# A change to a kernel

A Trainium2 kernel in raw Bass. Each change is traced through the code before it is run; then its result is given, and at the end why.

## The inputs

From the reference program:

~~~python
D_MODEL = 1024
BATCH = 1
SEQ = 256
DEPTH = 2
HEAD_DIM = 64
SWA_Q_HEADS = 8
SWA_KV_HEADS = 2
SWA_G = SWA_Q_HEADS // SWA_KV_HEADS
DSA_Q_HEADS = 8
DSA_KV_HEADS = 1
DSA_G = DSA_Q_HEADS // DSA_KV_HEADS
IDX_HEADS = 8
IDX_DIM = 32
TOPK_MAX = 256
WINDOW = 128
BLOCK = 128
ROPE_THETA = 10000.0
PLE_DIM = 256
MIX_WIDTH = (SWA_Q_HEADS + DSA_Q_HEADS) * HEAD_DIM
D_FF = -(-(8 * D_MODEL) // (3 * 256)) * 256
DN_ALPHA = (2 * DEPTH) ** 0.25
DN_BETA = (8 * DEPTH) ** -0.25
LN_EPS = 1e-5
NEG = -1e30
IN_SIZES = (SWA_Q_HEADS * HEAD_DIM, SWA_KV_HEADS * HEAD_DIM, SWA_KV_HEADS * HEAD_DIM,
            DSA_Q_HEADS * HEAD_DIM, DSA_KV_HEADS * HEAD_DIM, DSA_KV_HEADS * HEAD_DIM,
            IDX_HEADS * IDX_DIM, IDX_DIM, IDX_HEADS)
IN_COLS = sum(IN_SIZES)
MEM_LEN = 256
MLA_HEADS = 8
MLA_NOPE = 64
MLA_ROPE = 32
MLA_V = 64
MLA_Q_RANK = 384
MLA_KV_RANK = 256
ROPE_BASE = 10000.0
NSA_HEADS = 8
NSA_KV_HEADS = 2
NSA_GROUP = NSA_HEADS // NSA_KV_HEADS
NSA_DH = 64
def setup_inputs(seed=0):
    out = dict(first_inputs(seed))
    for name, value in second_inputs(seed + 1).items():
        if name != "x":
            out[name + "_2"] = value
    return out
def setup_inputs(seed=0):
    import zlib
    import numpy as np
    out = dict(_drawn_inputs(seed))
    spreads = {}
    factors = {'attn_sinks': 8.0,
     'idx_k_g': 7.342,
     'idx_k_b': 8.0,
     'ln_in_g_2': 2.711,
     'ln_mem_g_2': 8.0,
     'ln_mem_b_2': 5.586,
     'mla_cq_g_2': 8.0,
     'mla_ckv_g_2': 8.0,
     'nsa_pe_k_2': 8.0,
     'nsa_w1_k_2': 3.11,
     'nsa_b1_k_2': 8.0,
     'nsa_w2_k_2': 3.294,
     'nsa_pe_v_2': 8.0,
     'nsa_b1_v_2': 8.0,
     'ffn_conv_b_2': 6.466}
    for name, (base, spread) in spreads.items():
        noise = np.random.default_rng([zlib.crc32(name.encode()), seed]).standard_normal(out[name].shape)
        drawn = base * np.exp(spread * noise) if base else spread * noise
        out[name] = __import__('jax').numpy.asarray(drawn.astype(out[name].dtype))
    for name, factor in factors.items():
        out[name] = (out[name] * factor).astype(out[name].dtype)
    return out
~~~

## The kernel

This version passes the check below. Parts that the changes do not touch are left out, as marked.

~~~python
from contextlib import ExitStack
import math
import numpy as np
import concourse.bass as bass
from concourse import mybir
F32 = mybir.dt.float32
F32R = mybir.dt.float32r
I32 = mybir.dt.int32
ALU = mybir.AluOpType
ACT = mybir.ActivationFunctionType
AX = mybir.AxisListType
P = 128
S = 256
NT = S // P
D = 1024
KD = D // P
L = 2
TC = 256
FF = 2816
FS = FF // TC
H = 8
DH = 64
LN_EPS = 1e-5
RMS_EPS = 1e-6
ALPHA = (2 * L) ** 0.25
MASKED = -1e31
NEG = -1e30
TAKEN = -3e38
TOPK = min(256, S // 4)
LOWEST = -3.4e38
QA, KA, VA, QB, KB, VB, QI, KI, WI, IN1 = 0, 512, 640, 768, 1280, 1344, 1408, 1664, 1696, 1704
IN1_GROUPS = ((KB, IN1), (QB, KB), (QA, 512), (512, QB))
CQ, CKV, KR, NQ, KC, KSL, VSL, KWN, VWN, GL, IN2 = 0, 384, 640, 672, 1184, 1440, 1568, 1696, 1824, 1952, 1976
IN2_GROUPS = ((0, 512), (512, 1024), (1024, 1536), (1536, IN2))
QR, KVR = 384, 256
XR = 2 * NT
NC = 15
MD = 96
KVW = 160
SLOTS1 = (1, 2, 3, 5, 7, 9)
SLOTS2 = (1, 3, 5, 9, 11, 13)
FIRST_HALF = {(1, 0): 0, (1, 1): 6, (2, 0): 14, (2, 1): 24}
BORDER_HALF = 12
HI_STEPS = {1: (6, 8, 9), 2: (10, 12, 13)}
LO_STEPS = {1: (7, 9, 10), 2: (11, 13, 14)}
XQ_HALF = (20, 30)
FFN_HALF = (22, None)
CMP_STEPS = (0, 1, 4)
LAG_STEP = 6
NL = 5
NW = 3
SWA, DSA, SLC, WIN, MLA = "swa", "dsa", "slc", "win", "mla"
def constants():
    i = np.arange(P)[:, None]
    j = np.arange(S)[None, :]
    diag = (j - P) > i
    causal = np.where(diag, MASKED, 0.0)
    band = np.where(diag | ((j < P) & (j <= i)), MASKED, 0.0)
    slope = 2.0 ** -np.arange(1, H + 1)
    dist = P + i - j
    alibi = np.where(dist[:, None, :] < 0, MASKED, -slope[None, :, None] * dist[:, None, :] * DH ** 0.5)
    t = np.arange(NT)[None, :, None, None] * P + i[:, :, None, None]
    end = np.arange(NC + 1)[None, None, None, :] * 16 + 31
    ok = (end <= t) & (end < NC * 16 + 31)
    cmp = np.where(ok, -slope[None, None, :, None] * (t - end), NEG)
    valid = (np.arange(NT)[None, :] * P + i >= 31).astype(np.float64)
    inv = (10000.0 ** -(np.arange(32) / 32)).astype(np.float32)
    ang = (np.arange(S, dtype=np.float32)[:, None] * inv[None, ::2]).astype(np.float32)
    ang = ang.reshape(NT, P, 16).transpose(1, 0, 2).reshape(P, NT * 16)
    out = {
        "ident": np.eye(P), "causal": causal, "band": band, "alibi": alibi.reshape(P, H * S),
        "cmpbias": cmp.reshape(P, NT * H * (NC + 1)), "valid": valid,
        "inv": np.broadcast_to(inv, (P, 32)), "mcos": np.cos(ang), "msin": np.sin(ang),
    }
    return {k: np.ascontiguousarray(v, dtype=np.float32) for k, v in out.items()}
def down_steps(s):
    if s == FS:
        return [FS - 2, FS - 1]
    return [s - 1] if 1 <= s < LAG_STEP else [s - 2] if s > LAG_STEP else []
def plan_tiles(w):
    tiles = []
    geo = {}
    def rows(a):
        return a.rearrange("(k p) n -> p k n", p=P)
    def by_groups(block, name, l, a, groups):
        q = 0
        for g, (c0, c1) in enumerate(groups):
            pieces = 2 if c1 - c0 > TC else 1
# ... lines 89 to 104 left out
            for j in down_steps(s):
                d(j)
    def memory_tile(n):
        lm, k = n // 16, n // 2 % 8
        tiles.append(((2, "kv", lm, k), rows(w["xa_wkv_2"][lm])[:, :, k * TC:(k + 1) * TC]))
    def memory_tiles(block, l):
        for n in range(FIRST_HALF[block, l], FIRST_HALF[block, l] + len(SLOTS1), 2):
            memory_tile(n)
    for l in range(L):
        tiles.append(((1, "pp", l, 0), rows(w["w_pp"][l])))
        by_groups(1, "in", l, rows(w["w_in"][l]), IN1_GROUPS)
        memory_tiles(1, l)
        by_groups(1, "o", l, rows(w["w_o"][l]), halves)
        by_groups(1, "pg", l, rows(w["w_pg"][l]), halves)
        gu = rows(w["w_gu"][l])
        ffn(1, l, gu[:, :, 0:FF], gu[:, :, FF:2 * FF], rows(w["w_down"][l]))
    memory_tile(BORDER_HALF)
    for l in range(L):
        by_groups(2, "in", l, rows(w["w_in_2"][l]), IN2_GROUPS)
        for k in range(2):
            tiles.append(((2, "uq", l, k), rows(w["mla_w_uq_2"][l])[:, :, k * 384:(k + 1) * 384]))
        tiles.append(((2, "ukv", l, 0), rows(w["mla_w_ukv_2"][l])))
        tiles.append(((2, "w1", l, 0), rows(w["nsa_w1_k_2"][l])))
        tiles.append(((2, "w1", l, 1), rows(w["nsa_w1_v_2"][l])))
        memory_tiles(2, l)
        by_groups(2, "out", l, rows(w["w_out_2"][l]), halves)
        memory_tile(XQ_HALF[l])
        for k in range(4):
            tiles.append(((2, "xq", l, k), rows(w["xa_wq_2"][l])[:, :, k * TC:(k + 1) * TC]))
        by_groups(2, "xo", l, rows(w["xa_wo_2"][l]), halves)
        if FFN_HALF[l] is not None:
            memory_tile(FFN_HALF[l])
        up = rows(w["ffn_w_up_2"][l])
        ffn(2, l, up[:, :, FF:2 * FF], up[:, :, 0:FF], rows(w["ffn_w_down_2"][l]))
    return tiles, {key: c for c, (key, _) in enumerate(tiles)}, geo
def plan_extra(ti):
    extra = {}
    for l in range(L):
        extra[ti[(1, "pg", l, 0)]] = ti[(1, "o", l, 3)]
        extra[ti[(2, "xq", l, 0)]] = ti[(2, "out", l, 3)]
        extra[ti[(2, "g", l, 0)]] = ti[(2, "xo", l, 3)]
    extra[ti[(1, "in", 1, 0)]] = ti[(1, "g", 0, FS - 1)]
    extra[ti[(2, "in", 0, 0)]] = ti[(1, "g", 1, FS - 1)]
    extra[ti[(2, "in", 1, 0)]] = ti[(2, "g", 0, FS - 1)]
    return extra
def plan_between(ti):
    behind = {(2, "in", 0, 2): BORDER_HALF}
    for l in range(L):
        behind[(2, "xq", l, 1)] = XQ_HALF[l]
        if FFN_HALF[l] is not None:
            behind[(2, "u", l, 0)] = FFN_HALF[l]
    return {ti[key]: ti[(2, "kv", n // 16, n // 2 % 8)] for key, n in behind.items()}
def passes(n, head, tail):
    both = [(q, t) for q in range(head, n - tail) for t in range(NT)]
    return ([(q, t) for t in range(NT) for q in range(head)] + both +
            [(q, t) for t in range(NT) for q in range(n - tail, n)])
def plan_units():
    units = []
    for l in range(L):
        units += [(1, l, kind, t) for kind in (SWA, DSA) for t in range(NT)]
    for l in range(L):
        units += [(2, l, MLA, t) for t in range(NT)] + [(2, l, kind, t) for t in range(NT) for kind in (SLC, WIN)]
    chunk0, m = [], 0
    for _, _, _, t in units:
        for _ in range(2):
            chunk0.append(m)
            m += t + 1
    chunk0.append(m)
    return units, chunk0
def mix_part(kind, t):
    return (0 if kind in (SWA, MLA) else 2) + t
def mix0(block, l):
    return 4 * (L * (block - 1) + l)
def build(nc, w, c, out):
    tiles, ti, geo = plan_tiles(w)
    extra = plan_extra(ti)
    n_tiles = len(tiles)
    between = plan_between(ti)
    order = []
    for i in range(n_tiles):
        if i not in between.values():
            order += [i, between[i]] if i in between else [i]
    ring = [i for i in order if i not in extra]
    seq = {i: q for q, i in enumerate(ring)}
    extra_use = {i: e for e, i in enumerate(sorted(extra))}
# ... lines 190 to 194 left out
    for i in halved:
        here = [e for e in extra if extra[e] == i]
        split_order += here + [i] if here and tiles[here[0]][0][1] == "in" else [i] + here
    rank = {i: q for q, i in enumerate(split_order)}
    load_order = []
    for i in order:
        load_order += [e for e in extra if extra[e] == i and tiles[e][0][1] == "in"]
        if i not in extra or tiles[i][0][1] != "in":
            load_order.append(i)
    def raw_room(i):
        return ring[seq[i] - NL] + 1 if seq[i] >= NL else 0
    def hi_room(i):
        if i in extra:
            return hi_room(extra[i])
        return split_ring[split_seq[i] - NW] + 1 if split_seq[i] >= NW else 0
    slots = {1: SLOTS1, 2: SLOTS2}
    units, chunk0 = plan_units()
    def memory_slot(block, l, step):
        if step not in slots[block]:
            return None
        return FIRST_HALF[block, l] + slots[block].index(step)
    def memory_key(block, l, q):
        n = FIRST_HALF[block, l] + 2 * q
        return 2, "kv", n // 16, n // 2 % 8
    def unit0(block, l):
        return next(u for u, x in enumerate(units) if x[0] == block and x[1] == l)
    with ExitStack() as ctx:
        def sb(name, shape, dt=F32):
            return ctx.enter_context(nc.sbuf_tensor(name, [P] + shape, dt))
        def sem(name):
            return ctx.enter_context(nc.semaphore(name))
        with nc.sbuf_tensor("raw", [P, NL, 2048], F32) as raw:
            pass
        wlo = sb("wlo", [NL, 2048], F32R)
        whi = sb("whi", [NW, 2048], F32R)
        xtok = sb("xtok", [NT, D])
        with nc.sbuf_tensor("sy", [P, 2, 2048], F32) as sy:
            pass
        ext = sb("ext", [2, 2048], F32R)
        xboth = sb("xboth", [2, KD, S], F32R)
        xhi, xlo = xboth[:, 0], xboth[:, 1]
        gb = sb("gb", [2, D])
        r1 = sb("r1", [4096])
        r2 = sb("r2", [4608])
        with nc.sbuf_tensor("r3r", [P, 4096], F32R) as r3r:
            pass
        r3 = sb("r3", [4096])
        rt = sb("rt", [2048])
        pt = sb("pt", [4, 512])
        plo = sb("plo", [512], F32R)
        with nc.sbuf_tensor("cblocks", [P, 2560], F32) as cblocks:
            pass
        rr = sb("rr", [2560], F32R)
        ident = sb("ident", [P])
        causal = sb("causal", [S])
        band = sb("band", [S])
        inv = sb("inv", [32])
        pos_i = sb("pos_i", [NT], I32)
        pos_f = sb("pos_f", [NT])
        cos64 = sb("cos64", [NT, 64])
        sin64 = sb("sin64", [NT, 64])
        cos32 = sb("cos32", [NT, 32])
        sin32 = sb("sin32", [NT, 32])
        pcol = sb("pcol", [5, P])
        stats = sb("stats", [NT, 4, 6])
        meanvar = sb("meanvar", [NT, 2])
        vare = sb("vare", [4])
        rstd = sb("rstd", [4])
        mhalf = sb("mhalf", [4])
        ones = sb("ones", [P])
        sinkb = sb("sinkb", [L, H])
        ikg = sb("ikg", [L, 2, 32])
        wi_s = sb("wi_s", [NT, H])
        top8 = sb("top8", [8])
        mx = sb("mx", [2, H])
        nmx = sb("nmx", [2, H])
        den = sb("den", [2, H])
        rden = sb("rden", [2, H])
        esink = sb("esink", [2, 2, H])
        memT = sb("memT", [KD, S])
        xraw = sb("xraw", [2048])
        cmpbias = sb("cmpbias", [NT, H * 16])
        valid = sb("valid", [NT])
        mcos = sb("mcos", [NT, 16])
        msin = sb("msin", [NT, 16])
        w2s = sb("w2s", [L, 2, DH])
        hcmp = sb("hcmp", [2, 2 * NC])
        hrow = sb("hrow", [2, P])
        kct = sb("kct", [16])
        vbd = sb("vbd", [2, 4 * DH])
        krope = sb("krope", [NT, 32])
        gates = sb("gates", [NT, 3 * H])
        varc = sb("varc", [4])
        rstdc = sb("rstdc", [4])
        cmx = sb("cmx", [NT * H])
        cden = sb("cden", [NT * H])
        coef = sb("coef", [NT * H])
        xmx = sb("xmx", [4, NT])
        xden = sb("xden", [4, NT])
        psw = ctx.enter_context(nc.psum_tensor("psw", [P, 4, 512], F32))
        psa = ctx.enter_context(nc.psum_tensor("psa", [P, 4, 512], F32))
        tile_loaded = [sem(f"tile_loaded{i}") for i in range(NL)]
        extra_loaded = sem("extra_loaded")
        mem_turned = sem("mem_turned")
        mem_ready = sem("mem_ready")
        hi_ready = sem("hi_ready")
        lo_ready = sem("lo_ready")
        tile_done = sem("tile_done")
        ident_loaded = sem("ident_loaded")
        angles_loaded = sem("angles_loaded")
        consts_loaded = sem("consts_loaded")
        params_loaded = sem("params_loaded")
        x_loaded = [sem(f"x_loaded{t}") for t in range(NT)]
        p_loaded = sem("p_loaded")
        gb_loaded = sem("gb_loaded")
        ones_ready = sem("ones_ready")
        gb_spread = sem("gb_spread")
        gb_ready = sem("gb_ready")
# ... lines 313 to 371 left out
        kvm_ready = sem("kvm_ready")
        km_roped = sem("km_roped")
        mla_turned = sem("mla_turned")
        mla_ready = sem("mla_ready")
        cmp_x = sem("cmp_x")
        cmp_out = sem("cmp_out")
        cmp_h_turned = sem("cmp_h_turned")
        cmp_gelu = sem("cmp_gelu")
        cmp_kv = sem("cmp_kv")
        cmp_kv_ready = sem("cmp_kv_ready")
        cmp_scores = sem("cmp_scores")
        cmp_shifted = sem("cmp_shifted")
        cmp_exp = sem("cmp_exp")
        cmp_turned = sem("cmp_turned")
        cmp_pT = sem("cmp_pT")
        cmp_scaled = sem("cmp_scaled")
        kv_part = sem("kv_part")
        kv_staged = sem("kv_staged")
        kv_stored = [sem(f"kv_stored{i}") for i in range(2)]
        kv_loaded = sem("kv_loaded")
        xq_ready = sem("xq_ready")
        xs_done = sem("xs_done")
        xmax_done = sem("xmax_done")
        xo_joined = sem("xo_joined")
        xexp_done = sem("xexp_done")
        xp_ready = sem("xp_ready")
        xp_turned = sem("xp_turned")
        xpT_ready = sem("xpT_ready")
        low_out = sem("low_out")
        ffn_summed = sem("ffn_summed")
        conv_first = sem("conv_first")
        conv_done = sem("conv_done")
        prow = r3[:, 0:5 * P].rearrange("p (j c) -> p j c", j=5)
        gb_row = r1[0:1, 0:2 * D].rearrange("p (i d) -> p i d", i=2)
        angs = r3[:, 1024:1024 + 6 * NT * 32].rearrange("p (j c) -> p j c", j=6)
        iscore = r3[:, 13 * S:13 * S + NT * S].rearrange("p (t k) -> p t k", t=NT)
        dmask = r2[:, NT * 13 * P:NT * 13 * P + NT * S].rearrange("p (t k) -> p t k", t=NT)
        memory = xraw[:].rearrange("p (t d) -> p t d", t=NT)
        gb2 = r3[:, 0:2 * D].rearrange("p (i d) -> p i d", i=2)
        soft = sy[:].rearrange("p b (h k) -> p b h k", h=H)
        proj1 = r1[:, 0:NT * IN1].rearrange("p (t c) -> p t c", t=NT)
        roped = r2[:, 0:NT * 13 * P].rearrange("p (t c) -> p t c", t=NT)
        headT = r3[:, 0:13 * S].rearrange("p (b s) -> p b s", b=13)
        relu = sy[:, 1, :].rearrange("p (h k) -> p h k", h=H)
        ple = rt[:].rearrange("p (t d) -> p t d", t=NT)
        ptok = pt[:, 0, :].rearrange("p (t d) -> p t d", t=NT)
        pT = [cblocks[:, 2048:2560].rearrange("p (k s) -> p k s", k=2), r3[:, 0:512].rearrange("p (k s) -> p k s", k=2)]
        between_stage = pt[:, 3, :].rearrange("p (b c) -> p b c", b=2)
        stage = [r1[:, 3584:4096].rearrange("p (b c) -> p b c", b=2), gb[:, 1, 512:1024].rearrange("p (b c) -> p b c", b=2)]
        hid_parts = [(rr[:, 512 * b:512 * b + 512], rr[:, 1024 + 512 * b:1024 + 512 * b + 512]) for b in range(2)]
        hid_parts += [(rr[:, 2048:2560], plo[:])]
        def hidden(s):
            return hid_parts[s % 3]
        alibi = rt[:].rearrange("p (h k) -> p h k", h=H)
        proj2 = r1[:, 0:NT * IN2].rearrange("p (t c) -> p t c", t=NT)
        qm = r2[:, 0:NT * H * MD].rearrange("p (t c) -> p t c", t=NT)
        kvm = r2[:, 2048:2048 + NT * H * KVW].rearrange("p (t h c) -> p t h c", t=NT, h=H)
        ctmp = r3[:, 0:5 * S].rearrange("p (k s) -> p k s", k=5)
        mqT = r3[:, 0:H * S].rearrange("p (h s) -> p h s", h=H)
        mkT = r3[:, H * S:2 * H * S].rearrange("p (h s) -> p h s", h=H)
        nsaT = gb[:].rearrange("p a b -> p (a b)")[:, 0:6 * S].rearrange("p (b s) -> p b s", b=6)
        cT_hi = rr[:, 0:5 * S].rearrange("p (k s) -> p k s", k=5)
        cT_lo = rr[:, 5 * S:10 * S].rearrange("p (k s) -> p k s", k=5)
        kdup = sy[:, 0, 0:1024].rearrange("p (t q e d) -> p t q e d", t=NT, q=4, e=2)
        nqp = sy[:, 1, 0:1024].rearrange("p (t c) -> p t c", t=NT)
        mtmp = sy[:, 0, 1024:2048].rearrange("p (i c) -> p i c", i=4)
        pcmp = cblocks[:, 2048:2560].rearrange("p (t h n) -> p t h n", t=NT, h=H)
        cx = pt[:, 1:3, :].rearrange("p a b -> p (a b)").rearrange("p (q s) -> p q s", q=4)
        scmp = cblocks[:, 512:512 + NT * H * 16].rearrange("p (t c) -> p t c", t=NT)
        pcT = cblocks[:, 0:512].rearrange("p (j q) -> p j q", j=4)
        cf = [cblocks[:, 1000 * i:1000 * i + 16 * 2 * NC].rearrange("p (j g n) -> p j g n", j=16, g=2) for i in range(2)]
        xkT = r1[:, 0:2048].rearrange("p (k s) -> p k s", k=KD)
        xvt = r1[:, 2048:4096].rearrange("p (t d) -> p t d", t=NT)
        xqT = r3[:, 0:2048].rearrange("p (k s) -> p k s", k=KD)
        xsoft = sy[:, 0, :].rearrange("p (t h k) -> p t h k", t=NT, h=4)
        hidf = r1[:, 0:512]
        conv_a = r1[:, 1536:2560].rearrange("p (b c s) -> p b c s", b=2, c=2)
        conv_g = r1[:, 2560:3584].rearrange("p (b c s) -> p b c s", b=2, c=2)
        gsum = r2[:, 0:512]
        usum = r2[:, 512:1024]
        low_part = r2[:, 1024:2048].rearrange("p (i c s) -> p i c s", i=2, c=2)
        gact = r1[:, 512:1536].rearrange("p (b c) -> p b c", b=2)
        egate = r1[:, 1536:3584].rearrange("p (b c) -> p b c", b=4)
        def place(buf, i):
            if i in extra:
                return {"raw": xraw[:], "lo": ext[:, 1, :], "hi": ext[:, 0, :]}[buf]
            return {"raw": raw[:, seq[i] % NL, :], "lo": wlo[:, seq[i] % NL, :], "hi": whi[:, hseq.get(i, 0) % NW, :]}[buf]
        def tile_flat(buf, i):
            ap = tiles[i][1]
            return place(buf, i)[:, 0:ap.shape[1] * ap.shape[2]]
        def tile_view(buf, i):
            return tile_flat(buf, i).rearrange("p (k c) -> p k c", k=tiles[i][1].shape[1])
        def loaded(i):
            if i in extra:
                return extra_loaded, 16 * (extra_use[i] + 1)
            return tile_loaded[seq[i] % NL], 16 * (seq[i] // NL + 1)
        def bank2(ps, b):
            return ps[:, b, :].rearrange("p (t c) -> p t c", t=2)
        def token_bank(g, t):
            return psw[:, 2 * t + g % 2, :]
        def turned_bank(t, b):
            return psa[:, 2 * t + b, :].rearrange("p (k s) -> p k s", k=4)
        def bc(ap, n):
            return ap.unsqueeze(1).broadcast_to([P, n, ap.shape[1]])
        def bci(ap, n):
            return ap.unsqueeze(2).broadcast_to([P, ap.shape[1], n])
        norms = {}
        def add_norm(key, g, b, place=gb):
            norms[key] = dict(n=len(norms) - (block_two in norms), g=g, b=b, place=place,
                              loads=sum("g" in x for x in norms.values()) + 1)
        block_two = (2, "in", 0)
        add_norm((1, "in", 0), w["ln_in_g"], w["ln_in_b"])
        norms[(2, "mem", 0)] = dict(n=1, place=None)
        for l in range(L):
            add_norm((1, "1", l), w["ln1_g"][l], w["ln1_b"][l])
            add_norm((1, "2", l), w["ln2_g"][l], w["ln2_b"][l])
        add_norm(block_two, w["ln_in_g_2"], w["ln_in_b_2"], gb2)
        norms[block_two]["n"] = norms[(1, "2", L - 1)]["n"]
        for l in range(L):
            add_norm((2, "1", l), w["ln1_g_2"][l], w["ln1_b_2"][l])
            add_norm((2, "2", l), w["ln2_g_2"][l], w["ln2_b_2"][l])
            add_norm((2, "3", l), w["ln3_g_2"][l], w["ln3_b_2"][l])
        gb_before = {}
        for l in range(L):
            gb_before[ti[(1, "in", l, 6)]] = (1, "1", l)
            gb_before[ti[(1, "g", l, 2)]] = (1, "2", l)
            gb_before[between[ti[(2, "xq", l, 1)]]] = (2, "1", l)
            gb_before[ti[(2, "xo", l, 1)]] = (2, "2", l)
# ... lines 500 to 509 left out
        for l in range(L):
            part_list += [(1, "in", l, g) for g in range(4)]
            part_list += [(1, name, l, g) for name in ("o", "pg") for g in range(2)]
            part_list += [(1, "d", l, h) for h in range(3)]
        for l in range(L):
            part_list += [(2, "in", l, g) for g in range(4)]
            part_list += [(2, name, l, g) for name in ("out", "xo") for g in range(2)]
# ... lines 517 to 555 left out
        block = ctx.enter_context(nc.Block())
        @block.sync
        def _(sp):
# ... lines 559 to 572 left out
            for i in load_order:
# ... lines 574 to 580 left out
                elif key[1] == "xo" and key[3] == 0:
# ... lines 582 to 591 left out
                if i in extra:
                    if extra_use[i]:
                        sp.wait_ge(tile_done, max(e for e in extra if e < i) + 1)
                    else:
                        sp.wait_ge(mem_turned, 4)
                elif i not in extra and raw_room(i):
# ... lines 598 to 605 left out
                sp.dma_start(tile_view("raw", i), tiles[i][1]).then_inc(loaded(i)[0], 16)
                if i == 3:
                    for t in range(NT):
                        sp.dma_start(memory[:, t, :], w["mem_2"][0, t * P:(t + 1) * P, :]).then_inc(mem_loaded, 16)
# ... lines 610 to 620 left out
        def _(pe):
            def take(key):
                pe.wait_ge(lo_ready, rank[ti[key]] + 1)
                return tile_view("hi", ti[key]), tile_view("lo", ti[key])
# ... lines 625 to 666 left out
            def by_features(key, bank, ah, al, ready=None):
# ... lines 668 to 693 left out
            def by_features_by_token(keys, ready, read, turns):
                views = [bank.rearrange("p (i s) -> p i s", i=2) for bank in (psw[:, b, :] for b in range(4))]
                for i, key in enumerate(keys):
                    pe.wait_ge(hi_ready, rank[ti[key]] + 1)
                    wh = tile_view("hi", ti[key])
# ... lines 699 to 733 left out
            def memory_half(n, out=psa[:, 3, 0:TC]):
                key, half = (2, "kv", n // 16, n // 2 % 8), n % 2
                pe.wait_ge(*loaded(ti[key]))
                weight, piece = tile_view("raw", ti[key]), slice(half * P, (half + 1) * P)
# ... lines 738 to 867 left out
            for l in range(L):
# ... lines 869 to 871 left out
                weight = tile_view("raw", ti[(1, "pp", l, 0)])
# ... lines 873 to 904 left out
                def memory_turns():
                    if l == 0:
                        norm_turns((2, "mem", 0), 0, memory)
                        pe.wait_ge(params_ready, 1)
                        norm_turns((2, "mem", 0), 1, memory)
# ... lines 910 to 950 left out
                token_stage(1, "pg", l, 4, (1, "1", l), 3, 0, before={(2, 0): lambda: norm_turns((1, "1", l), 1)})
# ... lines 952 to 960 left out
            for l in range(L):
# ... lines 962 to 1028 left out
                for i in range(2):
# ... lines 1030 to 1032 left out
                    w1 = tile_view("raw", ti[key])
# ... lines 1034 to 1107 left out
                def cross_query(h):
                    by_features((2, "xq", l, h), bank2(psw, h), xhi, xlo, (2, "1", l) if h == 0 else None)
# ... lines 1110 to 1146 left out
                token_stage(2, "xo", l, 4, (2, "xa", l), 0, 3, lambda g, t: None,
# ... lines 1148 to 1153 left out
        def _(act):
            nxt = [0]
            def split(i):
                act.wait_ge(*loaded(i))
                if i not in extra and hi_room(i):
                    act.wait_ge(tile_done, hi_room(i))
                nc.scalar.activation(tile_flat("hi", i), tile_flat("raw", i), ACT.Copy).then_inc(hi_ready, 1)
            def serve(key):
                while nxt[0] < len(split_order) and hi_room(split_order[nxt[0]]) <= ti[key] + 1:
                    split(split_order[nxt[0]])
                    nxt[0] += 1
            def serve_extra(key):
                while nxt[0] <= rank[ti[key]]:
                    split(split_order[nxt[0]])
                    nxt[0] += 1
            def turned_hi(key, t, hi=xhi):
                for b in range(2):
                    act.wait_ge(act_turned, 4 * turn[key] + 2 * t + b + 1)
                    nc.scalar.activation(hi[:, 4 * b:4 * b + 4, t * P:(t + 1) * P], turned_bank(t, b),
# ... lines 1173 to 1193 left out
            def around_norm(block, name, l, norm_key, by_features, extra_key, halves=None):
# ... lines 1195 to 1203 left out
                if by_features:
# ... lines 1205 to 1280 left out
            for l in range(L):
                x_in = (1, "in", 0) if l == 0 else (1, "2", l - 1)
                for t in range(NT):
# ... lines 1284 to 1290 left out
                    if t == 0 and l == 0:
                        split(2)
                        nxt[0] = 2
# ... lines 1294 to 1341 left out
                around_norm(1, "o", l, (1, "1", l), False, (1, "pg", l, 0))
# ... lines 1343 to 1345 left out
                evict(1, "pg", l, 4, 3, gate_exp_out, {(1, 0): lambda: turned_hi((1, "1", l), 1)})
# ... lines 1347 to 1363 left out
            for l in range(L):
# ... lines 1365 to 1436 left out
                around_norm(2, "out", l, (2, "1", l), True, (2, "xq", l, 0), XQ_HALF[l])
# ... lines 1438 to 1449 left out
                for h in range(4):
                    act.wait_ge(tile_done, ti[(2, "xq", l, h)] + 1)
                    nc.scalar.activation(xqT[:, 2 * h:2 * h + 2, :], bank2(psw, h), ACT.Copy).then_inc(xq_ready, 1)
                    serve((2, "xq", l, h))
# ... lines 1454 to 1461 left out
                around_norm(2, "xo", l, (2, "2", l), True, (2, "g", l, 0), FFN_HALF[l])
                for s in range(FS + 1):
                    f = FS * (L + l) + s
                    if s < FS:
                        for i, (name, buf, whole, ch0) in enumerate((("g", conv_g, gsum, 22 + 2 * s),
# ... lines 1467 to 1471 left out
                            for ch in range(2):
                                cc = ch0 + ch
                                ins = nc.scalar.activation(buf[:, f % 2, ch, :], whole[:, ch * S:(ch + 1) * S],
# ... lines 1475 to 1497 left out
        def _(dve):
            nxt = [0]
            v = nc.vector
            def split(i):
                dve.wait_ge(hi_ready, rank[i] + 1)
                v.tensor_tensor(tile_flat("lo", i), tile_flat("raw", i), tile_flat("hi", i).bitcast(F32),
                                ALU.subtract).then_inc(lo_ready, 1)
            def serve(key):
                while nxt[0] < len(split_order) and hi_room(split_order[nxt[0]]) <= ti[key] + 1:
                    split(split_order[nxt[0]])
                    nxt[0] += 1
            def serve_extra(key):
                while nxt[0] <= rank[ti[key]]:
                    split(split_order[nxt[0]])
                    nxt[0] += 1
            scaled = [0]
            def norm(key, x, t, signal=True):
# ... lines 1515 to 1523 left out
                v.scalar_tensor_tensor(out=x[:, t, :], in0=x[:, t, :], scalar=meanvar[:, t, 0:1],
                                       in1=nm["place"][:, 0, :], op0=ALU.subtract, op1=ALU.mult)
# ... lines 1526 to 1537 left out
            def turned_lo(key, t, hi=xhi, lo=xlo):
                tok = slice(t * P, (t + 1) * P)
                for b in range(2):
                    dve.wait_ge(act_hi, 4 * turn[key] + 2 * t + b + 1)
                    ks = slice(4 * b, 4 * b + 4)
                    v.tensor_tensor(lo[:, ks, tok], turned_bank(t, b), hi[:, ks, tok].bitcast(F32),
                                    ALU.subtract).then_inc(act_ready, 1)
            def mixed_lo(key):
                for b in range(4):
                    dve.wait_ge(act_hi, 4 * turn[key] + b + 1)
                    ks = slice(2 * b, 2 * b + 2)
                    v.tensor_tensor(xlo[:, ks, :], bank2(psa, b), xhi[:, ks, :].bitcast(F32),
                                    ALU.subtract).then_inc(act_ready, 1)
# ... lines 1551 to 1560 left out
            def attention(block, l, mask, scale, between=lambda step: None):
                first = 2 * unit0(block, l)
                count = 2 * sum(1 for x in units if x[0] == block and x[1] == l)
                for i in range(first, first + count + 3):
                    if i < first + count:
# ... lines 1566 to 1582 left out
                        if kind == SWA:
                            v.tensor_tensor(m, m, hs(sinkb[:, l, :]), ALU.max)
                            dve.drain()
                            v.tensor_tensor(hs(esink[:, u % 2, 0, :]), hs(sinkb[:, l, :]), m, ALU.subtract)
# ... lines 1587 to 1595 left out
                            v.tensor_tensor(dn, dn, hs(esink[:, u % 2, 1, :]), ALU.add)
                            dve.drain()
                        ins = v.reciprocal(rd, dn)
                        if kind in (SLC, WIN):
                            dve.drain()
                            gate = gates[:].rearrange("p t (h b) -> p b t h", b=3)
                            ins = v.tensor_tensor(rd, rd, hs(gate[:, 1 if kind == SLC else 2, t, :]), ALU.mult)
                        ins.then_inc(rden_ready, 1)
                    if i < first + count:
                        between(i - first)
                    if i - 3 >= first and i % 2 == 0:
                        kind, t = units[(i - 3) // 2][2:]
                        if kind != SLC:
                            j = mix_part(kind, t)
                            dve.wait_ge(mix_hi, mix0(block, l) + j + 1)
                            ks, tok = slice(2 * j - 2 * t, 2 * j - 2 * t + 4), slice(t * P, (t + 1) * P)
                            v.tensor_tensor(xlo[:, ks, tok], psa[:, 2, :].rearrange("p (k s) -> p k s", k=4),
                                            xhi[:, ks, tok].bitcast(F32), ALU.subtract).then_inc(mix_ready, 1)
                    if i - first in LO_STEPS[block]:
                        serve(memory_key(block, l, LO_STEPS[block].index(i - first)))
            def residual_norm(block, name, l, norm_key, by_features, extra_key):
                def join(t, half):
                    h = slice(half * 512, (half + 1) * 512)
                    ins = v.scalar_tensor_tensor(out=xtok[:, t, h], in0=xtok[:, t, h], scalar=ALPHA,
                                                 in1=token_bank(half, t), op0=ALU.mult, op1=ALU.add)
                    if name == "xo" and t and half:
                        ins.then_inc(xo_joined, 1)
                    dve.drain()
                    v.bn_stats(stats[:, t, half, :], xtok[:, t, h])
                serve_extra(extra_key)
                serve((block, name, l, 0))
                for half in range(2):
                    dve.wait_ge(part_done, part[(block, name, l, half)])
                    join(0, half)
                norm(norm_key, xtok, 0)
                if not by_features:
                    serve((block, name, l, 1))
                    turned_lo(norm_key, 0)
                dve.wait_ge(tile_done, ti[(block, name, l, 1)] + 1)
                join(1, 0)
                if by_features:
                    turned_lo(norm_key, 0)
                dve.wait_ge(tile_done, ti[(block, name, l, 3)] + 1)
                join(1, 1)
                norm(norm_key, xtok, 1)
                if by_features:
                    turned_lo(norm_key, 1)
                serve((block, name, l, 2))
                if not by_features:
                    turned_lo(norm_key, 1)
                serve((block, name, l, 3))
            def ffn_sum(block, l, s, i):
                dve.wait_ge(low_out, 2 * (FS * (l + L * (block - 1)) + s) + i + 1)
                v.tensor_tensor((gsum, usum)[i].rearrange("p (c s) -> p c s", c=2), psw[:, 2 * i:2 * i + 2, 0:S],
                                low_part[:, i], ALU.add).then_inc(ffn_summed, 1)
            def ffn_norm(block, l, norm_key, join, next_key=None, turn_key=None, early=True):
                key = (block, "d", l, FS - 1)
                def joined(t, half):
                    h = slice(half * 512, (half + 1) * 512)
                    if t and half:
                        dve.wait_ge(tile_done, ti[key] + 1)
                    else:
                        dve.wait_ge(part_done, part[(block, "d", l, 2 * t + half)])
                    join(t, h, psa[:, 2 * t + half, :])
                    dve.drain()
                    v.bn_stats(stats[:, t, half, :], xtok[:, t, h])
                def norms_of(t):
                    norm(norm_key, xtok, t, next_key is None)
                    if next_key is not None:
                        dve.drain()
                        half_stats(xtok, t)
                        norm(next_key, xtok, t)
                joined(0, 0)
                joined(0, 1)
                norms_of(0)
                joined(1, 0)
                if early:
                    turned_lo(turn_key, 0)
                joined(1, 1)
                norms_of(1)
                if turn_key is not None:
                    if not early:
                        turned_lo(turn_key, 0)
# ... lines 1679 to 1734 left out
            nxt[0] = 2
            norm((1, "in", 0), xtok, 1)
            for l in range(L):
                serve((1, "pp", l, 0))
                if l == 0:
# ... lines 1740 to 1742 left out
                    for t in range(NT):
                        half_stats(memory, t)
# ... lines 1745 to 1750 left out
                    for t in range(NT):
                        scaled[0] += 1
                        dve.wait_ge(ln_rstd, scaled[0])
                        for half in range(2):
                            h = slice(half * 512, (half + 1) * 512)
                            v.tensor_scalar(memory[:, t, h], memory[:, t, h], meanvar[:, t, 0:1], rstd[:, t:t + 1],
                                            ALU.subtract, ALU.mult).then_inc(x_ready, 1)
# ... lines 1758 to 1770 left out
                for q in range(7):
                    if q < 6:
                        serve((1, "in", l, q))
                    if q == 1:
# ... lines 1775 to 1787 left out
                        for t in range(NT):
                            v.tensor_scalar(ki[:, t, :], ki[:, t, :], meanvar[:, t, 0:1], rstd[:, t:t + 1],
                                            ALU.subtract, ALU.mult)
# ... lines 1791 to 1851 left out
                residual_norm(1, "o", l, (1, "1", l), False, (1, "pg", l, 0))
                for q in range(4):
                    serve((1, "pg", l, q))
# ... lines 1855 to 1864 left out
                for s in range(FS + 1):
                    f = FS * l + s
                    if s < FS:
# ... lines 1868 to 1879 left out
                        v.tensor_tensor(hl, hidf, hh.bitcast(F32), ALU.subtract).then_inc(hid_ready, 1)
# ... lines 1881 to 1900 left out
            for l in range(L):
                for k in range(8):
                    serve((2, "in", l, k))
                    if k == 3:
# ... lines 1905 to 1926 left out
                        v.tensor_tensor(krope[:, :, 0:16], tm[0], tm[1], ALU.subtract)
# ... lines 1928 to 1930 left out
                    for b in range(3):
# ... lines 1932 to 1935 left out
                        v.tensor_tensor(cT_lo[:, ks, :], ctmp[:, ks, :], cT_hi[:, ks, :].bitcast(F32),
                                        ALU.subtract).then_inc(cT_ready, 1)
# ... lines 1938 to 1951 left out
                v.tensor_tensor(q1, tm[0], tm[1], ALU.subtract)
# ... lines 1953 to 1979 left out
                def compressed(step):
# ... lines 1981 to 1987 left out
                    if step == CMP_STEPS[1]:
# ... lines 1989 to 1998 left out
                        v.tensor_tensor(s3, s3, bci(cmx[:], 16), ALU.subtract).then_inc(cmp_shifted, 1)
# ... lines 2000 to 2017 left out
                residual_norm(2, "out", l, (2, "1", l), True, (2, "xq", l, 0))
# ... lines 2019 to 2029 left out
                serve((2, "xq", l, 0))
                for h in range(4):
                    cross_max(h)
                    if h < 3:
                        serve((2, "xq", l, h + 1))
                    cross_divide(h)
                mixed_lo((2, "xa", l))
                residual_norm(2, "xo", l, (2, "2", l), True, (2, "g", l, 0))
                def taps(l, s, i, buf, whole, ch0):
                    f = FS * (L + l) + s
                    dve.wait_ge(conv_first, 2 * (FS * l + s) + i + 1)
                    for tap, lag in ((1, 1), (0, 2)):
                        for ch in range(2):
                            cc = 44 * tap + ch0 + ch
                            o = buf[:, f % 2, ch, lag:S]
# ... lines 2045 to 2050 left out
                for s in range(FS + 1):
                    f = FS * (L + l) + s
                    if s < FS:
# ... lines 2054 to 2065 left out
                        v.tensor_tensor(hl, hidf, hh.bitcast(F32), ALU.subtract).then_inc(hid_ready, 1)
# ... lines 2067 to 2077 left out
        def _(pool):
            g = nc.gpsimd
            scaled = [0]
            def norm_scale(token_tiles=range(NT)):
                for t in token_tiles:
                    scaled[0] += 1
                    pool.wait_ge(ln_var, scaled[0])
                    g.tensor_tensor(rstd[:, t:t + 1], vare[:, t:t + 1], mhalf[:, t:t + 1],
                                    ALU.pow).then_inc(ln_rstd, 1)
# ... lines 2087 to 2091 left out
                    nk = (units[u][3] + 1) * P
                    x = soft[:, u % 2].rearrange("p (a q) k -> p a q k", a=2)[:, :, 2 * hf:2 * hf + 2, 0:nk]
                    rd = rden[:, u % 2, :].rearrange("p (a q) -> p a q", a=2)[:, :, 2 * hf:2 * hf + 2]
                    pool.wait_ge(rden_ready, i + 1)
                    if nk == P:
                        g.tensor_tensor(x, x, rd.unsqueeze(3).broadcast_to([P, 2, 2, nk]),
                                        ALU.mult).then_inc(prob_ready, 1)
                    else:
                        for b in range(2):
                            g.tensor_tensor(x[:, :, b:b + 1], x[:, :, b:b + 1],
                                            rd[:, :, b:b + 1].unsqueeze(3).broadcast_to([P, 2, 1, nk]),
                                            ALU.mult).then_inc(prob_ready, 1)
            pool.wait_ge(mhalf_ready, 1)
            norm_scale()
            norm_scale()
            pool.wait_ge(tables_ready, 1)
            for l in range(L):
                pool.wait_ge(ki_var, l + 1)
                g.tensor_tensor(rstd[:, 0:NT], vare[:, 0:NT], mhalf[:, 0:NT], ALU.pow).then_inc(ki_rstd, 1)
                t1 = pt[:, 1:3, :].rearrange("p a b -> p (a b)")[:, 0:640].rearrange("p (h d) -> p h d", h=10)
                t2 = pt[:, 2:4, :].rearrange("p a b -> p (a b)")[:, 384:1024].rearrange("p (h d) -> p h d", h=10)
                x = proj1[:, 0, QA:QA + 640].rearrange("p (h d) -> p h d", h=10)
                for h0, h1 in ((0, H), (H, H + 2)):
                    pool.wait_ge(proj_ready, 8 * l + (5 if h0 == 0 else 7))
                    n, hs = h1 - h0, slice(h0, h1)
                    g.tensor_tensor(t1[:, hs], x[:, hs], bc(cos64[:, 0, :], n), ALU.mult)
                    g.tensor_tensor(t2[:, hs, 0:32], x[:, hs, 32:64], bc(sin64[:, 0, 0:32], n), ALU.mult)
                    g.tensor_tensor(t2[:, hs, 32:64], x[:, hs, 0:32], bc(sin64[:, 0, 32:64], n), ALU.mult)
                    pool.drain()
                    if h0 == 0:
                        g.tensor_tensor(roped[:, 0, 0:4 * P].rearrange("p (r a d) -> p a r d", a=2, d=DH),
                                        t1[:, 0:8, :].rearrange("p (a r) d -> p a r d", a=2),
                                        t2[:, 0:8, :].rearrange("p (a r) d -> p a r d", a=2), ALU.add)
                    else:
                        g.tensor_tensor(roped[:, 0, 4 * P:5 * P].rearrange("p (h d) -> p h d", h=2),
                                        t1[:, 8:10, :], t2[:, 8:10, :], ALU.add).then_inc(qka_roped[0], 1)
                attention(1, l)
                norm_scale()
                for t in range(NT):
                    for _ in range(2 if l == L - 1 else 1):
                        norm_scale([t])
            for l in range(L):
                pool.wait_ge(c_var, l + 1)
                g.tensor_tensor(rstdc[:], varc[:], mhalf[:], ALU.pow).then_inc(c_rstd, 1)
                pool.wait_ge(proj2_ready, 8 * l + 6)
                for t in range(NT):
                    ins = g.tensor_copy(nqp[:, t, :].rearrange("p (r g d) -> p g r d", r=4, g=2),
                                        proj2[:, t, NQ:NQ + 512].rearrange("p (g r d) -> p g r d", g=2, r=4))
                ins.then_inc(kd_ready, 1)
                pool.wait_ge(proj2_ready, 8 * l + 6)
                for e in range(2):
                    ins = g.tensor_copy(kdup[:, :, :, e, :],
                                        proj2[:, :, KC:KC + 256].rearrange("p t (q d) -> p t q d", q=4))
                ins.then_inc(kd_ready, 1)
                attention(2, l)
                for _ in range(3):
                    norm_scale()
_NAMES = [
    "x", "p", "positions", "ln_in_g", "ln_in_b", "w_in", "attn_sinks", "idx_k_g", "idx_k_b", "w_o", "ln1_g", "ln1_b",
    "w_gu", "w_down", "w_pg", "w_pp", "ln2_g", "ln2_b", "mem_2", "ln_in_g_2", "ln_in_b_2", "ln_mem_g_2",
    "ln_mem_b_2", "w_in_2", "mla_cq_g_2", "mla_w_uq_2", "mla_ckv_g_2", "mla_w_ukv_2", "nsa_pe_k_2", "nsa_w1_k_2",
    "nsa_b1_k_2", "nsa_w2_k_2", "nsa_pe_v_2", "nsa_w1_v_2", "nsa_b1_v_2", "nsa_w2_v_2", "w_out_2", "ln1_g_2",
    "ln1_b_2", "xa_wq_2", "xa_wkv_2", "xa_wo_2", "ln2_g_2", "ln2_b_2", "ffn_w_up_2", "ffn_conv_w_2",
    "ffn_conv_b_2", "ffn_w_down_2", "ln3_g_2", "ln3_b_2",
]
def kernel(**inputs):
    import concourse.bacc as bacc
    from concourse.bass_utils import run_bass_kernel_spmd
    nc = bacc.Bacc("TRN2", target_bir_lowering=False, num_devices=1, dynamic_dma_scratch_size=1024)
    arrays, w, c = {}, {}, {}
    for name in _NAMES:
        a = np.ascontiguousarray(inputs[name])
        arrays[f"in_{name}"] = a
        w[name] = nc.dram_tensor(f"in_{name}", a.shape, mybir.dt.from_np(a.dtype), kind="ExternalInput").ap()
# ... lines 2166 to 2172 left out
~~~

## The check

Each version is built for the chip and then run in the instruction-level simulator with its race detector on. The run must end, and the outputs must be finite and agree with the reference within bounds. A version can fail by a data race, a semaphore race, a deadlock, NaN or inf, wrong values, a read of memory that it has not written, or a refusal by the build. The simulator fills memory that was never written with NaN and refuses most reads of bytes that still belong to an earlier tile.

## Change 1, to the kernel above

~~~diff
--- before.py
+++ after.py
@@ -47,8 +47,8 @@
 FFN_HALF = (22, None)
 CMP_STEPS = (0, 1, 4)
 LAG_STEP = 6
-NL = 5
-NW = 3
+NL = 6
+NW = 5
 SWA, DSA, SLC, WIN, MLA = "swa", "dsa", "slc", "win", "mla"
 def constants():
     i = np.arange(P)[:, None]
@@ -139,13 +139,6 @@
     return tiles, {key: c for c, (key, _) in enumerate(tiles)}, geo
 def plan_extra(ti):
     extra = {}
-    for l in range(L):
-        extra[ti[(1, "pg", l, 0)]] = ti[(1, "o", l, 3)]
-        extra[ti[(2, "xq", l, 0)]] = ti[(2, "out", l, 3)]
-        extra[ti[(2, "g", l, 0)]] = ti[(2, "xo", l, 3)]
-    extra[ti[(1, "in", 1, 0)]] = ti[(1, "g", 0, FS - 1)]
-    extra[ti[(2, "in", 0, 0)]] = ti[(1, "g", 1, FS - 1)]
-    extra[ti[(2, "in", 1, 0)]] = ti[(2, "g", 0, FS - 1)]
     return extra
 def plan_between(ti):
     behind = {(2, "in", 0, 2): BORDER_HALF}
@@ -230,7 +223,6 @@
         xtok = sb("xtok", [NT, D])
         with nc.sbuf_tensor("sy", [P, 2, 2048], F32) as sy:
             pass
-        ext = sb("ext", [2, 2048], F32R)
         xboth = sb("xboth", [2, KD, S], F32R)
         xhi, xlo = xboth[:, 0], xboth[:, 1]
         gb = sb("gb", [2, D])
@@ -272,7 +264,6 @@
         rden = sb("rden", [2, H])
         esink = sb("esink", [2, 2, H])
         memT = sb("memT", [KD, S])
-        xraw = sb("xraw", [2048])
         cmpbias = sb("cmpbias", [NT, H * 16])
         valid = sb("valid", [NT])
         mcos = sb("mcos", [NT, 16])
@@ -406,7 +397,7 @@
         angs = r3[:, 1024:1024 + 6 * NT * 32].rearrange("p (j c) -> p j c", j=6)
         iscore = r3[:, 13 * S:13 * S + NT * S].rearrange("p (t k) -> p t k", t=NT)
         dmask = r2[:, NT * 13 * P:NT * 13 * P + NT * S].rearrange("p (t k) -> p t k", t=NT)
-        memory = xraw[:].rearrange("p (t d) -> p t d", t=NT)
+        memory = cblocks[:, 0:2048].rearrange("p (t d) -> p t d", t=NT)
         gb2 = r3[:, 0:2 * D].rearrange("p (i d) -> p i d", i=2)
         soft = sy[:].rearrange("p b (h k) -> p b h k", h=H)
         proj1 = r1[:, 0:NT * IN1].rearrange("p (t c) -> p t c", t=NT)
@@ -453,8 +444,6 @@
         gact = r1[:, 512:1536].rearrange("p (b c) -> p b c", b=2)
         egate = r1[:, 1536:3584].rearrange("p (b c) -> p b c", b=4)
         def place(buf, i):
-            if i in extra:
-                return {"raw": xraw[:], "lo": ext[:, 1, :], "hi": ext[:, 0, :]}[buf]
             return {"raw": raw[:, seq[i] % NL, :], "lo": wlo[:, seq[i] % NL, :], "hi": whi[:, hseq.get(i, 0) % NW, :]}[buf]
         def tile_flat(buf, i):
             ap = tiles[i][1]
~~~

### Trace

1. The diff, hunk by hunk.
 - `NL` 5 to 6 and `NW` 3 to 5: slot counts of `raw`/`wlo` and `whi`, and the semaphores `tile_loaded`.
 - `plan_extra` returns `{}`: ring, split order, `extra_loaded`, `mem_turned` wait.
 - `ext` is removed: the line directly after the closed `sy` block.
 - `xraw` is removed.
 - `memory` moves to `cblocks[:, 0:2048]`.
 - `place` loses its extra branch.

2. Space. `raw`/`wlo` grow by 2048·4 = 8192 B per partition and `whi` by 2·8192 = 16384 B. The removals are `ext`, 2·2048·4 = 16384 B, and `xraw`, 8192 B. The net is 0 B if `sy` still costs nothing of its own. The printed total comes to about 226 KB both before and after, against 224 KiB = 229376 B less the 1024 B DMA scratch the code asks for. No refusal follows from the size, and only under the assumption that `sy` shares its bytes.

3. Does an empty `extra` break the plans? `split_order` takes the `[i] + here` form with `here` empty, and `load_order` just appends each `i`. `loaded(i)` always gives `tile_loaded[seq[i] % 6]` with 16·(seq//6+1). In the sync stream `if i in extra` is never taken, so `max(...)` over an empty set is never evaluated. These close.

4. Does `serve_extra` now wait on a tile not yet done? In `residual_norm(1, "o", ...)` it runs before `serve((block, name, l, 0))`, and splits up to (1,"pg",l,0). Taking the split order as o0, o1, o2, o3, pg0, `hi_room(pg0)` is `split_ring[split_seq - 5] + 1`, a tile before o0, already consumed by an earlier stage. With `NW` = 3 this would have asked for o1; 5 avoids that wait. The same count holds for out0..3 then xq0, and xo0..3 then g0. For raw slots, six back from pg0 reaches past the four o tiles to a memory tile before them. The plan of `halved` is in lines left out, so this rests on the printed ranks; no cycle is visible.

5. Does `memory` in `cblocks[0:2048]` meet another writer? The DMA is issued at `i == 3` near the start. `rr` shares `cblocks` and is first used by `hidden(s)` in the first FFN, after attention. `pT[0]` is `cblocks[2048:2560]`, disjoint. `scmp`, `pcT`, `cf` and `cT_hi` belong to block 2. The removed wait `sp.wait_ge(mem_turned, 4)` guarded a reload of `xraw`, which no longer exists. Order against the first FFN follows through the layer's projections and attention on PE. No printed overlap in time is found.

6. What does `sy` share bytes with now? The source has `with nc.sbuf_tensor("sy", [P, 2, 2048], F32) as sy: pass`, then the next `sb(...)`. The language frees a tensor at the end of its context, so the next allocation takes the place. The pattern is confirmed by the pairs `raw`/`wlo` (both NL·2048), `r3r`/`r3` (4096 each) and `cblocks`/`rr` (2560 each): each is followed by a same-sized tensor meant as its alias. Before the change `sy` (4096 words) was followed by `ext` (2·2048 = 4096 words). After it, the following allocation is `xboth = sb("xboth", [2, KD, S], F32R)`, 2·8·256 = 4096 words. So `sy[:, 0]` becomes the bytes of `xhi` and `sy[:, 1]` those of `xlo`.

7. Are `sy` and `xboth` live together? `soft = sy[:]` with `soft[:, u % 2]` holds a unit's probabilities. The Pool stream scales them in place: `x = soft[:, u % 2]...`, `pool.wait_ge(rden_ready, i + 1)`, `g.tensor_tensor(x, x, rd...)`. In the same attention loop DVE writes the mixed output: `if i - 3 >= first and i % 2 == 0`, then `v.tensor_tensor(xlo[:, ks, tok], psa[:, 2, :]..., xhi[:, ks, tok]...)`. These are live together.

8. First trips, block 1, l = 0, `first` = 0. At i = 4, (i−3)//2 = 0 gives unit (SWA, t = 0). `mix_part` is 0, `ks` = 0:4, `tok` = 0:128. So `xlo` words k·256 + 0..127, k = 0..3, are written in `sy[:, 1]`, after ACT wrote the same words of `xhi` in `sy[:, 0]`. Half-unit i = 3 belongs to u = 1 (t = 1, nk = 256), in `soft[:, 1]`, hf = 1: heads 2, 3, 6, 7. Heads 2 and 3 occupy words 512..1023 of `sy[:, 1]`. The overlap is words 512..639 and 768..895.

9. Is there an order between those two? Pool's multiply for i = 3 waits on `rden_ready` ≥ 4, and the DVE write waits on `mix_hi` ≥ `mix0(1, 0) + 0 + 1` = 1, which concerns unit 0's output. The wait on `mix_hi` says nothing about unit 1's multiply or about PE's later read of unit 1's probabilities. The engines run in parallel and are ordered only by semaphores (the Trainium skill, architecture page). On the other half, unit 2 at i = 4 fills `soft[:, 0]`, the words that ACT uses in the same trip for unit 0's `xhi`. The exact lag of `rden_ready` is in lines left out; whichever it is, PE's consumption of unit 1's probabilities has no printed link to the write of `xlo`.

10. Middle and last trips. DSA t = 0 uses j = 2, `ks` = 4:8, again over soft heads 4..7 of units 3 and up. In block 2 `kdup` and `nqp` in `sy` are written by Pool after `proj2_ready`, over `xhi`/`xlo`. `xsoft = sy[:, 0, :]` in cross attention lies on `xhi`, from which `xq` is projected. Even a lucky ordering would leave the mixed activations overwritten by later softmax values, so finite wrong numbers would follow at the output projection.

11. Weighing. Slot counts, split ranks and space hold on the printed lines. The removal of `ext` puts `sy` on `xboth`, and in the first attention two engines write the same words under unrelated semaphores. The race is met during the run, before any output can be compared; wrong values would be the consequence behind it. The forecast is a data race on `sy`/`xboth` in block 1's attention, with wrong values as the runner-up.

Verdict before the run: it fails with a data race (chance of passing: 5 in 100).

### Result

The version read memory that it had not written, or went out of bounds.

~~~text
RuntimeError: Attempt to read data for sbuf tensor xboth (id: 11) accessed memory that's potentially conflicting with
  - sy (line 224, 
~~~

## Trying a fix

Step 6 found this fault: the message reads `xboth` (id 11) over bytes that conflict with `sy`, line 224; the rest is cut. `sy` needs 16384 B of its own; returning one `raw` and one `whi` slot pays, as one `whi` slot frees only 8192 B.

~~~diff
--- before.py
+++ after.py
@@ -48,6 +48,6 @@
 CMP_STEPS = (0, 1, 4)
 LAG_STEP = 6
-NL = 6
-NW = 5
+NL = 5
+NW = 4
 SWA, DSA, SLC, WIN, MLA = "swa", "dsa", "slc", "win", "mla"
 def constants():
@@ -142,9 +142,9 @@
     return extra
 def plan_between(ti):
-    behind = {(2, "in", 0, 2): BORDER_HALF}
+    behind = {(2, "in", 0, 1): BORDER_HALF}
     for l in range(L):
-        behind[(2, "xq", l, 1)] = XQ_HALF[l]
+        behind[(2, "xq", l, 0)] = XQ_HALF[l]
         if FFN_HALF[l] is not None:
-            behind[(2, "u", l, 0)] = FFN_HALF[l]
+            behind[(2, "g", l, 0)] = FFN_HALF[l]
     return {ti[key]: ti[(2, "kv", n // 16, n // 2 % 8)] for key, n in behind.items()}
 def passes(n, head, tail):
@@ -200,5 +200,5 @@
         if i in extra:
             return hi_room(extra[i])
-        return split_ring[split_seq[i] - NW] + 1 if split_seq[i] >= NW else 0
+        return max(raw_room(i), split_ring[split_seq[i] - NW] + 1 if split_seq[i] >= NW else 0)
     slots = {1: SLOTS1, 2: SLOTS2}
     units, chunk0 = plan_units()
@@ -222,6 +222,5 @@
         whi = sb("whi", [NW, 2048], F32R)
         xtok = sb("xtok", [NT, D])
-        with nc.sbuf_tensor("sy", [P, 2, 2048], F32) as sy:
-            pass
+        sy = sb("sy", [2, 2048])
         xboth = sb("xboth", [2, KD, S], F32R)
         xhi, xlo = xboth[:, 0], xboth[:, 1]
@@ -485,5 +484,5 @@
             gb_before[ti[(1, "in", l, 6)]] = (1, "1", l)
             gb_before[ti[(1, "g", l, 2)]] = (1, "2", l)
-            gb_before[between[ti[(2, "xq", l, 1)]]] = (2, "1", l)
+            gb_before[between[ti[(2, "xq", l, 0)]]] = (2, "1", l)
             gb_before[ti[(2, "xo", l, 1)]] = (2, "2", l)
             gb_before[ti[(2, "g", l, 3)]] = (2, "3", l)
~~~

`sy` becomes private, and the space total equals the passing version's. `hi_room` now includes `raw_room`. Moving the `between` tiles one place earlier keeps their rooms at the first output tile or its like. Left-out uses of `between` and the new `memory` place are the remaining risks; passing is somewhat likelier than not. Chance of passing: 62 in 100.

The patched version passed the check.

The run confirms that a private `sy` with the returned slots passes; the patched version was not run on a chip. The patch cures the fault. It gives up the sixth `raw` slot and the fifth `whi` slot, but the extra tiles stay in the rings. The `hi_room` bound and the three `between` moves were not tested alone.

## Why change 1 failed

The rule is the check's own: most reads of bytes that still belong to another tensor are refused, whether or not semaphores order the accesses. Before the change `ext` took the bytes that `sy` had freed, and so kept `xboth` off them. A chip run (not run) would be harmed too, since by the code live activations are overwritten by softmax values.

The trace in hindsight. Steps 6 to 8 reached the cause, and their words and heads recount correctly. The slip is in steps 9 and 11. Step 9 offered "no printed link" as a race, with part of the order unseen, and step 11 ranked that race first: "The race is met during the run, before any output can be compared". It weighed only race against wrong values and did not test the check's own clause, "refuses most reads of bytes that still belong to an earlier tile". An alias with a live reader can meet that clause even when every access is ordered.

Following unit 3 in place of unit 1 would have shown it: `pool.wait_ge(rden_ready, i + 1)` with i = 6 comes after DVE's write at i = 4, so that overwrite is ordered and a later read of `xboth` is open to refusal. The cut message does not say which read was refused.

Step 4 counted only from `pg0` and its like. `hi_room` of `(1, "o", 0, 3)` at `NW` = 5 is the second memory tile plus 1, and its `raw_room` at `NL` = 6 is the first memory tile plus 1. `serve` of the sixth input tile would then not reach it. The order rests partly on left-out lines, and the run stopped at the refusal and does not decide this.

Step 10's "finite wrong numbers would follow" misses the same clause: the check refuses the read before a wrong value can reach an output. The patched version does not have the `sy`/`xboth` overlap, so the race named over it has no ground there.

To carry over. When a tensor allocated straight after an emptied `with nc.sbuf_tensor(...)` block is deleted, find which tensor inherits those bytes and whether its live range meets the old one's. If bytes last written under one name are then read under the other, expect the ownership check to refuse the read even if semaphores order the two. An alias whose bytes are written again under the reader's name before each read, as with `raw` and `wlo`, is not refused.
